# A change to a kernel

A Trainium2 kernel in raw Bass. Each change is traced through the code before it is run; then its result is given, and at the end why.

## The inputs

From the reference program:

~~~python
D_MODEL = 2048
BATCH = 1
SEQ = 128
DEPTH = 1
DEC_BATCH = 1
DEC_SEQ = 256
PAST_LEN = 128
GRID_W = 64
N_HEADS = 16
N_KV_HEADS = 4
HEAD_DIM = D_MODEL // N_HEADS
Q_WIDTH = N_HEADS * HEAD_DIM
KV_WIDTH = N_KV_HEADS * HEAD_DIM
HY_WIDTH = D_MODEL // 2
HY_SHORT_K = 3
HY_EMB_DIM = 33
HY_FILTER_HIDDEN = 64
HY_FAST_DECAY = 0.3
HY_SLOW_DECAY = 1.5
HY_DECAY_TARGET = 1e-2
N_BRANCH = 2
IN_WIDTH = Q_WIDTH + 2 * KV_WIDTH + 3 * HY_WIDTH + N_BRANCH * D_MODEL
N_EXPERTS = 16
EXPERT_FF = D_MODEL // 2
CAPACITY_FACTOR = 2
Q_BLOCK = 128
ROPE_THETA = 10000.0
NORM_EPS = 1e-6
kernel_name = 'hybrid_diffusion_attn_hyena_ec_step'
~~~

The reference program's inputs, by name, type and shape:

~~~text
x_prompt: float32 [1, 128, 2048]
x_sample: float32 [1, 256, 2048]
cache_k_ctx: float32 [1, 1, 128, 4, 128]
cache_v_ctx: float32 [1, 1, 128, 4, 128]
c: float32 [1, 2048]
c_ctx: float32 [2048]
w_ada: float32 [1, 2048, 12288]
b_ada: float32 [1, 12288]
g_pre_mix: float32 [1, 2048]
g_post_mix: float32 [1, 2048]
g_pre_ffn: float32 [1, 2048]
g_post_ffn: float32 [1, 2048]
w_in: float32 [1, 2048, 10240]
q_norm_g: float32 [1, 128]
k_norm_g: float32 [1, 128]
w_attn_o: float32 [1, 2048, 2048]
hy_conv_w: float32 [1, 3, 3072]
hy_conv_b: float32 [1, 3072]
hy_f1_w: float32 [1, 33, 64]
hy_f1_b: float32 [1, 64]
hy_sin_freq: float32 [1, 64]
hy_f2_w: float32 [1, 64, 64]
hy_f2_b: float32 [1, 64]
hy_f3_w: float32 [1, 64, 2048]
hy_skip: float32 [1, 1024]
w_hy_o: float32 [1, 1024, 2048]
w_out: float32 [1, 2048, 2048]
w_router: float32 [1, 2048, 16]
w_exp_gate: float32 [1, 16, 2048, 1024]
w_exp_up: float32 [1, 16, 2048, 1024]
w_exp_down: float32 [1, 16, 1024, 2048]
~~~

## The kernel

This version passes the check below. Parts that the changes do not touch are left out, as marked.

~~~python
from contextlib import ExitStack
import math
import numpy as np
import concourse.bass as bass
from concourse import mybir
F32 = mybir.dt.float32
ALU = mybir.AluOpType
ACT = mybir.ActivationFunctionType
AX_X = mybir.AxisListType.X
ds = bass.ds
P = 128
D = 2048
KT = D // P
NC_ = 512
HK = 8
TC, TL = 128, 256
T = TC + TL
TH = T // 2
MT = T // P
SEG = ((0, TC), (TC, T))
NH, NKV, HD = 16, 4, 128
# ... lines 22 to 24 left out
HYT = HYW // P
HYH = HYT // 2
PAIRS = range(2, 12)
PAST = 128
NE = 16
FF = D // 2
CAPC, CAPL = 2 * TC // NE, 2 * TL // NE
SLOTS = CAPC + CAPL
EPS = 1e-6
# ... lines 34 to 44 left out
NE1 = 6
NE2 = NE - NE1
SHIFT1, SCALE1, GATE1, SHIFT2, SCALE2, GATE2 = range(6)
C_COND, C_BADA, C_GPRE1, C_GPOST1, C_GPRE2, C_GPOST2, C_CW, C_CB, C_SKIP = 0, 32, 128, 144, 160, 176, 192, 264, 288
N_COLS = 296
T_ID, T_SEL2, T_SEL16, T_SLOT = 0, 128, 130, 146
N_TABS = 178
def paired(k):
    return slice(2 * P * (k // 2) + k % 2, 2 * P * (k // 2 + 1), 2)
def build(nc, x_prompt, x_sample, cache_k, cache_v, cols, w_ada, w_in_first, w_in, qk_g, w_attn_o, f1_w, f_vec, f2_w,
# ... lines 55 to 57 left out
    with ctx:
        def sb(name, n):
            return ctx.enter_context(nc.sbuf_tensor(name, [P, n], F32))
        def sem(name):
            return ctx.enter_context(nc.semaphore(name))
        def view(t, off, *dims):
            n = int(np.prod(dims))
            v = t[:, off:off + n]
            if len(dims) == 1:
                return v
            names = "abcd"[:len(dims)]
            return v.rearrange(f"p ({' '.join(names)}) -> p {' '.join(names)}",
                               **{k: d for k, d in zip(names[1:], dims[1:])})
        ring_t = sb("ring", 4 * HK * NC_)
        RA, RB, RC = sb("RA", MT * D), sb("RB", MT * D), sb("RC", MT * D)
        RE, RF, RG = sb("RE", 2 * MT * D), sb("RF", 3072), sb("RG", 2048)
        KC = sb("KC", N_COLS + N_TABS)
        MODS = sb("MODS", 192 + 64 + 64)
        SM = sb("SM", 184)
        XX = sb("XX", 3840)
        ring = view(ring_t, 0, 4, HK, NC_)
# ... lines 79 to 85 left out
        ident = KC[:, N_COLS + T_ID:N_COLS + T_ID + P]
        sel2 = KC[:, N_COLS + T_SEL2:N_COLS + T_SEL2 + 2]
        sel16 = KC[:, N_COLS + T_SEL16:N_COLS + T_SEL16 + 16]
        slot_no = KC[:, N_COLS + T_SLOT:N_COLS + T_SLOT + 32]
        mod = view(MODS, 0, 96, 2)
        amp = view(MODS, 192, 2, KT, 2)
# ... lines 92 to 98 left out
        res = view(RA, 0, MT, D)
# ... lines 100 to 108 left out
        rT = view(RC, 0, KT, T)
# ... lines 110 to 127 left out
        mix = view(RE, 0, MT, D)
        wr_amp = view(RG, 1024, 2, KT, 32)
        wr_shift = view(XX, 3072, 2, KT, NE)
        wr_sum, b_row = view(XX, 3584, 2 * NE), view(XX, 3616, 2, NE)
        g_rows = view(RE, 8192, 2, D)
        xeT = view(RE, 0, NE, KT, SLOTS)
# ... lines 134 to 159 left out
        w_t1, w_t2, w_t3 = (view(RB, j * 2048, HK, 2 * P) for j in range(3))
# ... lines 161 to 171 left out
        acc_b = [view(RG, 3 * NC_, NC_), view(RF, 2048, NC_)]
        cond = view(SM, 60, KT, 2)
        halves = picks[:, 30:32]
        rot = view(RG, 1536, 2, 2, HD)
# ... lines 176 to 186 stand in the diff
        neghalf = view(SM, 124, 12)
        rstd = view(SM, 24, 12)
        rstd3 = view(SM, 24, MT, 4)
        mx = view(SM, 36, 2, 3)
# ... lines 191 to 197 stand in the diff
        m8 = view(SM, 12, 8)
        rstd_r, ss_r = view(SM, 48, MT), view(SM, 51, MT)
        PS = ctx.enter_context(nc.psum_tensor("PS", [P, 8, 512], F32))
        HY_B, H0, H1, B_Q0, B_Q, B_S, B_P, B_O = ((4, 5), (2, 3)), (3, 5), (4, 2), 5, 6, (0, 1), (0, 1), 6
        B_T, B_TR1 = (0, 1, 6, 7), (4, 6, 0)
# ... lines 203 to 209 left out
        def bank(b, n=512, off=0, p0=0, p1=P):
            return PS[p0:p1, b, off:off + n]
        def sums_of(b, p0=0, p1=P):
            return bank(7, P, MODS_AT, p0, p1) if 16 <= b < 20 else bank(6, P, 64, p0, p1)
        landed = [sem(f"landed{j}") for j in range(4)]
        blocks_used = sem("blocks_used")
        out_copied, out_added = sem("out_copied"), sem("out_added")
        hy_tile, qkv_tile, wo_tile = (sem(n) for n in ("hy_tile", "qkv_tile", "wo_tile"))
        unit, unit_read, unit_added, unit_weights, mixed = (
            sem(n) for n in ("unit", "unit_read", "unit_added", "unit_weights", "mixed"))
# ... lines 220 to 229 left out
        means, roots = sem("means"), sem("roots")
# ... lines 231 to 245 left out
        wo_mul, gate_cols, gate_turned, gate_in = (
            sem(n) for n in ("wo_mul", "gate_cols", "gate_turned", "gate_in"))
        wr_zero, wr_split, b_mm, b_copied = (sem(n) for n in ("wr_zero", "wr_split", "b_mm", "b_copied"))
        res_ready, sumsq3, sumsq_r, tr2, tr2_v, tr2_a = (
            sem(n) for n in ("res_ready", "sumsq3", "sumsq_r", "tr2", "tr2_v", "tr2_a"))
        lg_mm, lg_cp, lg_nat, lg_sub, lg_exp, aff_ready, aff_tr, v_ready, v_tr, sel_ready, sel2_ready = (
            sem(n) for n in ("lg_mm", "lg_cp", "lg_nat", "lg_sub", "lg_exp", "aff_ready", "aff_tr",
                             "v_ready", "v_tr", "sel_ready", "sel2_ready"))
        gat, gat_lv, gat_ca, gat2, gat2_a = (sem(n) for n in ("gat", "gat_lv", "gat_ca", "gat2", "gat2_a"))
# ... lines 255 to 260 left out
            sem(n) for n in ("sumsq4", "diag2_ready", "g2_bc", "g2_used", "y_ready"))
        IN_QKV = 3 * len(PAIRS)
# ... lines 263 to 269 stand in the diff
        N_GA = N_GH + 20
        N_WO = N_GA + 24
        N_EX = N_WO + 8
        def from_ada(n):
            if N_QKV <= n < N_GH:
                return n % 4 >= 2
            if N_GH <= n < N_GA:
                return (n - N_GH) % 5 in (1, 4)
            if N_GA <= n < N_WO:
                return (n - N_GA) % 3 == 2
            return False
# ... lines 281 to 304 left out
        def unit_at(which, p, j):
            return HEAD_UNITS.index((which, p, j)) + 1
# ... lines 307 to 313 stand in the diff
            if n < N_GH:
                return unit_at("qkv", (n - N_QKV) // 4, 6 if n % 4 else 4)
            c, r = (n - N_GH) // 5, (n - N_GH) % 5
            return unit_at("proj", 2 * c + 1, 6) if r == 3 else unit_at("gate", 2 * c + r // 2, 6)
        def by_pe(n):
            return 4 * B_HY + 2 + sum(not from_ada(i) and not by_unit(i) for i in range(N_QKV, n + 1))
        def by_dve(n):
            return 8 + sum(from_ada(i) and not no_load(i) for i in range(N_QKV, n + 1))
        def qkv_at(i):
            return N_QKV + 4 * i
# ... lines 324 to 333 stand in the diff
            return home if home < 8 else (8, 9, 10, 13, 12, 11, 14, 15, 15, 14)[home - 8]
# ... lines 335 to 355 left out
        def _(sp):
# ... lines 357 to 415 left out
            def slot_free(n):
                if N_QKV <= n < N_QKV + 2:
                    sp.wait_ge(unit, unit_at("hyena", 10 + n - N_QKV, 6))
                elif n < N_QKV + 4:
# ... lines 420 to 429 stand in the diff
                    sp.wait_ge(blocks_used, by_pe(n - 4))
# ... lines 431 to 488 left out
            def first_expert():
                for q in range(1, PIECES):
# ... lines 491 to 495 left out
                    elif home in (8, 17):
                        sp.wait_ge(unit, unit_at("out", 3, 3))
                    elif home == 9:
                        sp.wait_ge(unit, unit_at("out", 3, 4))
# ... lines 500 to 508 stand in the diff
                            sp.wait_ge(piece_sem(17), before_pieces(17) + 16)
# ... lines 510 to 577 left out
        def _(pe):
            mm, trp = nc.tensor.matmul, nc.tensor.transpose
# ... lines 580 to 602 left out
            def block_in(n):
                pe.wait_ge(landed[n % 4], arrived(n))
# ... lines 605 to 963 left out
            def probabilities(h):
                pe.wait_ge(at_scaled, h + 1)
                for kt in range(3):
                    for qt in range(2):
                        o = kt * 256 + qt * P
                        trp(bank(B_P[o // 512], P, o % 512), prob[:, qt * 384 + kt * P:qt * 384 + (kt + 1) * P], ident)
                trp(bank(B_P[1], P, 256), prob[:, 768:896], ident).then_inc(at_trp, 1)
# ... lines 971 to 1131 left out
            def broadcast_gates(n0, b0, one, ready, done, used):
                for n in (n0, n0 + 1):
# ... lines 1134 to 1136 left out
                    mm(bank(b0 + n % 2), one, diag[:, n % 2, :], start=True, stop=True).then_inc(done, 1)
            def tile_columns(i):
                m = TILES[i]
                for c in range(4):
                    pe.wait_ge(res_ready, 4 * i + c + 1)
                    if i > 0:
                        pe.wait_ge(tr2_a, 4 * (i - 1) + c + 1)
                    elif c >= 2:
                        pe.wait_ge(b_copied, 1)
                    for j in range(4):
                        last = trp(bank(B_T[c], P, j * P), res[:, m, paired(4 * c + j)], ident)
                    last.then_inc(tr2, 1)
            def tile_logits(i):
                m = TILES[i]
# ... lines 1151 to 1175 stand in the diff
                lo, hi = slice(0, 2 * P), slice(2 * P, NC_)
                def part(b, x, w, start):
                    for k in range(HK):
                        last = mm(bank(b, 2 * P), x(k), w(k), start=start and k == 0, stop=k == HK - 1,
                                  skip_group_check=not start)
                    return last
                for j in range(j0, j1):
                    if j == 0:
                        if 0 < q < 3:
                            pe.wait_ge(wo_mul, 4 * q)
                        elif q == 3:
                            block_in(n)
                        last = part(b0, lambda k: mixT[:, k, P:2 * P], lambda k: wa[:, k, lo], True)
                    elif j == 1:
                        if 0 < q < 3:
                            pe.wait_ge(out_added, 3 * q)
                        elif q == 3:
                            block_in(n + 1)
                        last = part(b1, lambda k: mixT[:, HK + k, P:2 * P], lambda k: wb[:, k, lo], True)
                    elif j == 2:
                        pe.wait_ge(forms, 7)
                        pe.wait_ge(unit_weights, IN_OUT + 3 * q + 1)
                        pe.wait_ge(out_copied, 3 * q + 1)
                        last = part(b0, lambda k: w_s2[:, k, :], lambda k: w_t2[:, k, :], False)
                    elif j == 3:
                        pe.wait_ge(out_added, 3 * q + 1)
                        last = part(b1, lambda k: w_s1[:, k, :], lambda k: w_t1[:, k, :], True)
                    elif j == 4:
# ... lines 1204 to 1210 stand in the diff
                    else:
# ... lines 1212 to 1220 stand in the diff
                context_half(q, 1)
# ... lines 1222 to 1271 stand in the diff
                    pe.wait_ge(e_acc, 3 + 12)
                elif k == 8:
# ... lines 1274 to 1276 left out
                    pe.wait_ge(gat2_a, k - 1)
                b, kk, n = 6 + k % 2, paired(k), NE2 * CAPL
# ... lines 1279 to 1287 stand in the diff
                for m in range(MT):
                    last = trp(bank(4, P, m * P), sel_cur[:, m, :], ident)
# ... lines 1290 to 1298 left out
            def expert(e, pair=None, turn=None, at=3, rest=None, gates=False):
                first = at == 0
# ... lines 1301 to 1316 left out
                for i in range(KT // 2):
                    landing(2 * i)
                    landing(2 * i + 1)
                    for k in range(2):
# ... lines 1321 to 1327 stand in the diff
                            for u in range(2):
                                last = mm(bank(n, p0=64 * u, p1=64 * u + SLOTS),
                                          xeT[:, 0, kk, :] if first else x_cur[:, kk, :],
# ... lines 1331 to 1354 left out
                for n in range(2):
                    pe.wait_ge(e_h, e * 2 + (n + 1))
                    for j in range(4):
                        o, src, i_ = bank(2 + n, SLOTS, j * SLOTS), h_s[0:SLOTS, n, paired(j)], \
# ... lines 1359 to 1487 left out
        def _(act):
# ... lines 1489 to 1772 left out
            def row_squares(i):
                m = TILES[i]
                act.wait_ge(res_ready, 4 * i + 4)
                A(sq_scr, res[:, m, :], ACT.Square, accum_out=ss_r[:, m:m + 1]).then_inc(sumsq_r, 1)
                act.drain()
            def columns_copy(i, parts):
                m = TILES[i]
                for c in range(parts):
                    act.wait_ge(tr2, 4 * i + c + 1)
                    A(rT[:, 4 * c:4 * c + 4, m * P:(m + 1) * P], bank(B_T[c]).rearrange("p (k t) -> p k t", k=4),
                      ACT.Copy).then_inc(tr2_a, 1)
# ... lines 1784 to 1786 left out
            def context_squares(q):
                act.wait_ge(wo_tile, q + 1)
                sum_squares(bank(2 + q % 2), q)
            def read_out(q):
                b0, b1, c = 0 if q == 3 else 4, 1 if q == 3 else 5, q * NC_
                for j, (b, m, at) in ((0, (b0, 1, c)), (2, (b0, 1, c + 2 * P)), (3, (b1, 2, c + 2 * P))):
                    act.wait_ge(unit, unit_at("out", q, j))
                    A(mix[:, m, at:at + 2 * P], bank(b, 2 * P), ACT.Copy).then_inc(out_copied, 1)
            def latent_squares(q):
                c = q * NC_
                act.wait_ge(out_added, 3 * q + 3)
                sum_squares(mix[:, 1, c:c + NC_], 4 + q)
                sum_squares(mix[:, 2, c + 2 * P:c + NC_], 8 + q)
# ... lines 1800 to 1827 stand in the diff
            def gathered_rest(k):
                act.wait_ge(gat2, k + 1)
                A(xeT[:, NE1:NE, k, 0:CAPL], bank(6 + k % 2, NE2 * CAPL).rearrange("p (e s) -> p e s", e=NE2),
                  ACT.Identity, bias=mod[:, SHIFT2 * KT + k, 1:2], scale=amp[:, 1, k, 1:2])
                A(xeT[:, NE1:NE, k, CAPL:SLOTS],
                  bank(6 + k % 2, NE2 * CAPC, NE2 * CAPL).rearrange("p (e s) -> p e s", e=NE2),
                  ACT.Identity, bias=mod[:, SHIFT2 * KT + k, 0:1], scale=amp[:, 1, k, 0:1]).then_inc(gat2_a, 1)
            def scatter_matrix(p):
                act.wait_ge(sg_tr, p + 1)
                A(s_cur, bank(4, T), ACT.Copy).then_inc(sc_st, 1)
            def expert(e, odd, turn=None, rest=None, first=False):
# ... lines 1839 to 1841 left out
                for n in range(2):
# ... lines 1843 to 1845 left out
                    A(act_s[0:SLOTS, :], bank(n, p1=SLOTS), ACT.Silu).then_inc(e_silu, 1)
# ... lines 1847 to 1853 left out
                for i in range(2):
                    act.wait_ge(down_done, e * 2 + (i + 1))
                    for u in range(2):
# ... lines 1857 to 1862 stand in the diff
            expert(1, 1, turn=0)
# ... lines 1864 to 1905 left out
        def _(pool):
            g_ = nc.gpsimd
# ... lines 1908 to 1956 left out
            def third_weights(i):
                n = qkv_at(i)
                wa, wb = ring[:, n % 4], ring[:, (n + 1) % 4]
# ... lines 1960 to 1984 left out
            add_units("proj", KT // 2 - 1, 12)
# ... lines 1986 to 1995 stand in the diff
                pool.wait_ge(sg_tr, p)
                g_.tensor_copy(sel_cur, selG[:, :, ds(p, 1), :].rearrange("x m o s -> x m (o s)")).then_inc(sg_cur, 1)
# ... lines 1998 to 2003 left out
            g_.memset(ye[:, :, :], 0.0).then_inc(zeros, 1)
            pool.wait_ge(piece_used, RELEASES + 10)
            g_.memset(selG[:, :, :, :], 0.0).then_inc(zeros, 1)
            pool.wait_ge(sg_ready, MT)
            g_.tensor_copy(sel_cur, selG[:, :, 0, :]).then_inc(sg_cur, 1)
# ... lines 2009 to 2033 left out
        def _(dve):
            V = nc.vector
            ts_, tt, stt = V.tensor_scalar, V.tensor_tensor, V.scalar_tensor_tensor
# ... lines 2037 to 2640 left out
            def of_ring(q):
                n = N_WO + 2 * q
                return ring[:, n % 4], ring[:, (n + 1) % 4]
            def out_weights(q):
                wa, wb = of_ring(q)
                in_ring(N_WO + 2 * q)
                in_ring(N_WO + 2 * q + 1)
# ... lines 2648 to 2666 stand in the diff
                lo, hi = slice(c, c + 2 * P), slice(c + 2 * P, c + NC_)
                if part == 11:
                    dve.wait_ge(unit, unit_at("out", q, 1))
                    dve.wait_ge(out_copied, 3 * q + 1)
                    d, b = mix[:, 1, lo], b1
                elif part == 22:
                    dve.wait_ge(unit, unit_at("out", q, 4))
                    dve.wait_ge(out_copied, 3 * q + 3)
                    d, b = mix[:, 2, hi], b0
                else:
                    dve.wait_ge(unit, unit_at("out", q, 5))
                    dve.wait_ge(out_copied, 3 * q + 2)
                    d, b = mix[:, 1, hi], b1
                tt(d, d, bank(b, 2 * P), ALU.add).then_inc(out_added, 1)
# ... lines 2681 to 2707 left out
            def natural(x):
                return x.rearrange("x (h p j) -> x h p j", p=P, j=2)
            def turned(c, cols_):
                return g_rows[:, c, cols_].rearrange("x (h j p) -> x h p j", p=P, j=2)
# ... lines 2712 to 2723 stand in the diff
                else:
                    dve.wait_ge(sumsq3, done + 3)
                    tt(natural(mix[:, 2, hi]), natural(mix[:, 2, hi]), turned(1, hi), ALU.mult).then_inc(wo_mul, 1)
                    dve.wait_ge(sumsq3, done + 4)
                    tt(natural(mix[:, 2, lo]), natural(bank(0 if q == 3 else 4, 2 * P)), turned(1, lo), ALU.mult).then_inc(wo_mul, 1)
            for q in range(2):
# ... lines 2730 to 2735 left out
                if q > 0:
                    add_out(q, 11)
                fourth_out(q)
                add_out(q, 22)
                add_out(q, 12)
# ... lines 2741 to 2746 stand in the diff
                tt(wr_shift[:, c, :, :], wr[:, :, 0:NE],
                   mod[:, SHIFT2 * KT:(SHIFT2 + 1) * KT, c].unsqueeze(2).to_broadcast([P, KT, NE]), ALU.mult)
            dve.drain()
            for c in range(2):
                V.tensor_reduce(wr_sum[:, c * NE:(c + 1) * NE], wr_shift[:, c, :, :].rearrange("p k e -> p e k"),
                                AX_X, ALU.add).then_inc(wr_split, 1)
            def residual(i):
                m = TILES[i]
                dve.drain()
# ... lines 2756 to 2778 stand in the diff
            dve.wait_ge(xres_in, 32)
            add_out(3, 12)
            gated_out(3, 1)
# ... lines 2782 to 2832 stand in the diff
                   slot_no[:, 0:CAPC].unsqueeze(1).to_broadcast([P, n, CAPC]), ALU.is_equal)
            def selection_l(e0, e1):
                n = e1 - e0
                for t in range(2):
                    tt(selL[:, t, e0:e1, :], vsel[:, AT[1 + t], e0:e1].unsqueeze(2).to_broadcast([P, n, CAPL]),
                       slot_no.unsqueeze(1).to_broadcast([P, n, CAPL]), ALU.is_equal)
            def normalised_c(e0, e1, to_c, ready):
                ts_(to_c, selC[:, e0:e1, :].rearrange("p e s -> p (e s)"), rstd_r[:, 0:1], None, ALU.mult).then_inc(ready, 1)
            def normalised_l(e0, e1, to_l, ready):
# ... lines 2842 to 2867 stand in the diff
                    q = slice((2 * i + u) * NC_, (2 * i + u + 1) * NC_)
                    dve.wait_ge(e_sc, pair * 12 + (n + 1))
                    tt(facc[:, m, q], facc[:, m, q], bank(4 + n % 4), ALU.add).then_inc(e_acc, 1)
            def products(e, n):
                dve.wait_ge(e_silu, e * 2 + (n + 1))
                tt(h_s[0:SLOTS, n, :], act_s[0:SLOTS, :], bank(n, p0=64, p1=64 + SLOTS), ALU.mult).then_inc(e_h, 1)
# ... lines 2874 to 2919 left out
            def last_sum(c, m):
                n, cs = MT * c + m, slice(c * NC_, (c + 1) * NC_)
                dve.wait_ge(e_sc, 12 * (NE // 2 - 1) + n + 1)
                tt(facc[:, m, cs], facc[:, m, cs], bank(4 + n % 4), ALU.add).then_inc(e_acc, 1)
            def last_gate(c, m):
                cs = slice(c * NC_, (c + 1) * NC_)
# ... lines 2926 to 3060 left out
~~~

## The check

Each version is built for the chip and then run in the instruction-level simulator with its race detector on. The run must end, and the outputs must be finite and agree with the reference within bounds. A version can fail by a data race, a semaphore race, a deadlock, NaN or inf, wrong values, a read of memory that it has not written, or a refusal by the build. The simulator fills memory that was never written with NaN and refuses most reads of bytes that still belong to an earlier tile.

## Change 1, to the kernel above

~~~diff
--- before.py
+++ after.py
@@ -176,11 +176,12 @@
         wr = view(RG, 0, KT, 32)
         ones = view(RG, 512, P)
         diag = view(RF, 2048, 2, NC_)
-        lgr = view(RG, 512, T)
+        lgr_l, lgr_c = view(RG, 512, TL), view(RG, 768, TC)
         selC = view(RG, 1280, NE, CAPC)
-        sel1L, sel1C = view(RG, 768, 2, NE1 * CAPL), view(RG, 768 + 2 * NE1 * CAPL, NE1 * CAPC)
+        sel1L, sel1C = view(RG, 0, 2, NE1 * CAPL), view(RG, 2 * NE1 * CAPL, NE1 * CAPC)
         sel2C = view(KC, 0, NE2 * CAPC)
-        wk, cum = view(RG, 1280, T), view(RG, 1664, T)
+        wk_l, cum_l = view(RG, 1536, TL), view(RG, 1792, TL)
+        wk_c, cum_c = view(RG, 1024, TC), view(RG, 1152, TC)
         act_s, h_s = view(RF, 1536, NC_), view(RG, 0, 2, NC_)
         diag_y = view(RF, 1536, P)
         ss, ss_out = view(SM, 0, 12), view(SM, 0, 16)
@@ -191,7 +192,7 @@
         nb = view(SM, 42, 2, 3)
         rs = view(SM, 48, 2, 3)
         ri = view(SM, 54, 2, 3)
-        AT = (1, 0, 2)
+        AT = (2, 0, 1)
         TILES = (1, 2, 0)
         aff, vsel = view(SM, 56, 4, NE), view(SM, 136, MT, NE)
         smx = view(SM, 20, MT)
@@ -263,7 +264,7 @@
         IN_HEADS = IN_QKV + 2 * len(SEVEN)
         IN_GA = IN_HEADS + 5 * KT // 2
         IN_OUT = IN_GA + 4 * KT // 2
-        MEAN_QK, MEAN_OUT, MEAN_ROUTER, MEAN_Y = 1, 6, 9, 10
+        MEAN_QK, MEAN_OUT, MEAN_ROUTER, MEAN_Y = 1, (6, 7, 9), (8, 10), 11
         B_HY = ADA_A // 2
         N_QKV = 4 * (B_HY + 6)
         N_GH = N_QKV + 24
@@ -307,7 +308,7 @@
         def sum_at(which, p, c):
             return HEAD_SUMS.index((which, p, c)) + 1
         def by_unit(n):
-            return qkv_at(3) <= n < N_GA and not from_ada(n) or N_WO <= n < N_WO + 6
+            return qkv_at(3) <= n < N_GA and not from_ada(n) or N_WO <= n < N_WO + 4
         def last_unit(n):
             if n >= N_WO:
                 return unit_at("out", (n - N_WO) // 2, 6 if n % 2 else 4)
@@ -324,10 +325,10 @@
         QKV_ORDER = (4, 5, 0, 1, 2, 3)
         RING_A, RING_B, RING = [0, 1, 2, 3], [4, 5, 6, 7], [0, 1, 2, 3, 4, 5, 6, 7]
         SUMS, LATENT, CONTEXT, AHEAD, SELS, OUTS, FORMS = [8, 9, 10], [11], [12], [13], [14, 15], [16], [17]
-        HOMES = AHEAD + RING_A + SUMS[:1] + FORMS + SUMS[1:] + LATENT + RING_B + CONTEXT + SELS + OUTS + \
-            AHEAD + RING_A + SUMS + LATENT + RING_B + CONTEXT + SELS + \
-            FORMS + AHEAD + RING_A + LATENT + RING_B + CONTEXT + \
-            FORMS + AHEAD + RING_A + LATENT + CONTEXT + FORMS + AHEAD + RING + RING
+        HOMES = AHEAD + SUMS[:1] + FORMS + SUMS[1:] + LATENT + RING_A + RING_B + CONTEXT + SELS + OUTS + \
+            AHEAD + SUMS + LATENT + RING_A + RING_B + CONTEXT + SELS + \
+            FORMS + AHEAD + LATENT + RING_A + RING_B + CONTEXT + \
+            FORMS + AHEAD + LATENT + RING_A + CONTEXT + FORMS + AHEAD + RING + RING
         def home_of(e, q):
             return HOMES[e * PIECES + q] if e < 3 else q % 8
         def sem_of(home):
@@ -420,10 +421,10 @@
                     sp.wait_ge(ada_used, 7 + n - (N_QKV + 2))
                 elif from_ada(n - 4):
                     sp.wait_ge(ada_used, by_dve(n - 4))
-                elif n - 4 == N_WO + 6:
-                    sp.wait_ge(blocks_used, by_pe(N_WO - 1) + 1)
-                elif n - 4 == N_WO + 7:
-                    sp.wait_ge(wo_tile, 4)
+                elif n - 4 >= N_WO + 4 and n % 2 == 0:
+                    sp.wait_ge(blocks_used, by_pe(N_WO - 1) + (n - N_WO) // 2 - 3)
+                elif n - 4 >= N_WO + 4:
+                    sp.wait_ge(wo_tile, (n - N_WO) // 2 - 1)
                 elif by_unit(n - 4):
                     sp.wait_ge(unit, last_unit(n - 4))
                 else:
@@ -500,9 +501,9 @@
                     elif home == 10:
                         sp.wait_ge(unit, unit_at("out", 3, 6))
                     elif home == 11:
-                        sp.wait_ge(wo_mul, 15)
+                        sp.wait_ge(wo_mul, 14)
                     elif home == 12:
-                        sp.wait_ge(wo_mul, 16)
+                        sp.wait_ge(res_ready, 4 * MT)
                     else:
                         sp.wait_ge(lg_mm, MT)
                         if home == 14:
@@ -1151,25 +1152,30 @@
                 pe.wait_ge(tr2_a, min(4 * i + 4, 10))
                 if i == 2:
                     pe.wait_ge(tr2_v, 2)
+                else:
+                    pe.wait_ge(wo_mul, 11)
+                    pe.wait_ge(out_added, 9)
                 for k in range(KT):
                     g = k % 4
-                    last = mm(bank(2, P, m * P, p0=32 * g, p1=32 * g + 32), wr_amp[:, min(m, 1), k, :],
+                    last = mm(bank(2 if i == 2 else 4, P, i % 2 * P, p0=32 * g, p1=32 * g + 32), wr_amp[:, min(m, 1), k, :],
                               rT[:, k, m * P:(m + 1) * P], start=k < 4, stop=k >= KT - 4)
                 last.then_inc(lg_mm, 1)
-            def context_half(q, h):
+            def context_half(q, h, k0=0, k1=HK):
                 n = N_WO + 2 * q + h
-                block_in(n)
-                if q == 0:
-                    pe.wait_ge(mixed, KT + HK * (h + 1))
-                elif h == 0 and q >= 2:
-                    pe.wait_ge(wo_mul, 4 * (q - 2) + 1)
-                for k in range(HK):
+                if k0 == 0:
+                    block_in(n)
+                    if q == 0:
+                        pe.wait_ge(mixed, KT + HK * (h + 1))
+                    elif h == 0 and q >= 2:
+                        pe.wait_ge(wo_mul, 4 * (q - 2) + 1)
+                for k in range(k0, k1):
                     last = mm(bank(2 + q % 2), mixT[:, h * HK + k, 0:P], ring[:, n % 4, k, :],
-                              start=h == 0 and k == 0, stop=h == 1 and k == HK - 1)
-                if h:
-                    last.then_inc(wo_tile, 1)
-                elif q == 3:
-                    last.then_inc(blocks_used, 1)
+                              start=h == 0 and k == 0, stop=h == 1 and k == HK - 1, skip_group_check=k0 > 0)
+                if k1 == HK:
+                    if h:
+                        last.then_inc(wo_tile, 1)
+                    elif q >= 2:
+                        last.then_inc(blocks_used, 1)
             def out_units(q, j0, j1):
                 n, b0, b1 = N_WO + 2 * q, 0 if q == 3 else 4, 1 if q == 3 else 5
                 wa, wb = ring[:, n % 4], ring[:, (n + 1) % 4]
@@ -1204,7 +1210,7 @@
                         pe.wait_ge(unit_weights, IN_OUT + 3 * q + 2)
                         pe.wait_ge(out_copied, 3 * q + 2)
                         last = part(b0, lambda k: mixT[:, k, 2 * P:T],
-                                    (lambda k: w_t3[:, k, :]) if q == 3 else (lambda k: wa[:, k, hi]), False)
+                                    (lambda k: w_t3[:, k, :]) if q >= 2 else (lambda k: wa[:, k, hi]), False)
                     elif j == 5:
                         pe.wait_ge(out_copied, 3 * q + 3)
                         last = part(b1, lambda k: w_s4[:, k, :], lambda k: wb[:, k, hi], False)
@@ -1212,9 +1218,44 @@
                         pe.wait_ge(unit_weights, IN_OUT + 3 * q + 3)
                         pe.wait_ge(out_added, 3 * q + 2)
                         last = part(b0, lambda k: mixT[:, HK + k, 2 * P:T],
-                                    (lambda k: w_t2[:, k, :]) if q == 3 else (lambda k: wb[:, k, lo]), False)
+                                    (lambda k: w_t2[:, k, :]) if q >= 2 else (lambda k: wb[:, k, lo]), False)
                     last.then_inc(unit, 1)
-            for q in range(3):
+            def idle_products(n):
+                for _ in range(n):
+                    mm(bank(7, TL), ident, res[:, 0, 0:TL], start=True, stop=True)
+            def natural_logits(g):
+                pe.wait_ge(lg_cp, g + 1)
+                for t in range(1 if g else 2):
+                    last = mm(bank(3 if g else 5, NE, t * NE), (lgr_c if g else lgr_l)[:, t * P:(t + 1) * P], sel16,
+                              start=True, stop=True)
+                last.then_inc(lg_nat, 1)
+            def affinities_turned(g):
+                pe.wait_ge(aff_ready, g + 1)
+                for t in range(1 if g else 2):
+                    last = trp(bank(2 if g else 4, P, t * P, p1=NE), aff[:, 2 if g else t, :], ident)
+                last.then_inc(aff_tr, 1)
+            def slots_turned(g):
+                pe.wait_ge(v_ready, g + 1)
+                for t in range(1 if g else 2):
+                    last = trp(bank(3 if g else 5, NE, t * NE), (cum_c if g else cum_l)[0:NE, t * P:(t + 1) * P],
+                               ident[0:NE, 0:NE])
+                last.then_inc(v_tr, 1)
+            def gather_latents(k):
+                if k == 0:
+                    pe.wait_ge(sel_ready, 2)
+                elif k >= 2:
+                    pe.wait_ge(gat_lv, k - 1)
+                for t in range(2):
+                    last = mm(bank(4 + k % 2, NE1 * CAPL), res[:, 1 + t, paired(k)], sel1L[:, t, :],
+                              start=t == 0, stop=t == 1)
+                last.then_inc(gat, 1)
+            def gather_context(k):
+                if k == 0:
+                    pe.wait_ge(sel_ready, 3)
+                elif k >= 2:
+                    pe.wait_ge(gat_ca, k - 1)
+                mm(bank(2 + k % 2, NE1 * CAPC), res[:, 0, paired(k)], sel1C, start=True, stop=True).then_inc(gat, 1)
+            for q in range(2):
                 context_half(q, 0)
                 if q == 0:
                     ada_sums(23)
@@ -1222,50 +1263,43 @@
                 if q == 0:
                     pe.wait_ge(sums_read, 16)
                     trp(bank(6, P, 64), sums, ident).then_inc(cols_done, 1)
-                    out_units(0, 0, 2)
-                if q == 2:
-                    pe.wait_ge(wr_split, 2)
-                    mm(bank(6, 2 * NE), ones, wr_sum, start=True, stop=True).then_inc(b_mm, 1)
-                out_units(q, 0 if q else 2, 4)
-                out_units(q, 4, 7)
+                out_units(q, 0, 7)
+            out_units(2, 0, 7)
+            pe.wait_ge(wr_split, 2)
+            mm(bank(6, 2 * NE), ones, wr_sum, start=True, stop=True).then_inc(b_mm, 1)
             out_units(3, 0, 7)
-            context_half(3, 0)
+            context_half(2, 0)
             tile_columns(0)
-            context_half(3, 1)
+            context_half(2, 1, 0, 2)
             tile_columns(1)
+            context_half(2, 1, 2, 4)
             tile_logits(0)
-            tile_columns(2)
+            context_half(2, 1, 4, 5)
             tile_logits(1)
-            tile_logits(2)
-            def idle_products(n):
-                for _ in range(n):
-                    mm(bank(7, TL), ident, res[:, 0, 0:TL], start=True, stop=True)
-            pe.wait_ge(lg_cp, 1)
-            for m in range(MT):
-                last = mm(bank(3, NE, m * NE), lgr[:, m * P:(m + 1) * P], sel16, start=True, stop=True)
-            last.then_inc(lg_nat, 1)
-            idle_products(4)
-            pe.wait_ge(aff_ready, 1)
-            for t in range(2):
-                last = trp(bank(4, P, t * P, p1=2 * NE), aff[:, 2 * t:2 * t + 2, :].rearrange("p a e -> p (a e)"), ident)
-            last.then_inc(aff_tr, 1)
-            idle_products(11)
-            pe.wait_ge(v_ready, 1)
-            for t in range(2):
-                last = trp(bank(5, 2 * NE, t * 2 * NE), cum[0:2 * NE, t * P:(t + 1) * P], ident[0:2 * NE, 0:2 * NE])
-            last.then_inc(v_tr, 1)
-            def gather(k):
-                if k >= 2:
-                    pe.wait_ge(gat_lv, k - 1)
-                    pe.wait_ge(gat_ca, k - 1)
-                b, kk, n = 4 + k % 2, paired(k), NE1 * CAPL
-                if k == 0:
-                    pe.wait_ge(sel_ready, 2)
-                for t in range(2):
-                    mm(bank(b, n), res[:, 1 + t, kk], sel1L[:, t, :], start=t == 0, stop=t == 1)
-                if k == 0:
-                    pe.wait_ge(sel_ready, 3)
-                mm(bank(2 + k % 2, NE1 * CAPC), res[:, 0, kk], sel1C, start=True, stop=True).then_inc(gat, 1)
+            context_half(2, 1, 5, 7)
+            natural_logits(0)
+            context_half(2, 1, 7, HK)
+            context_half(3, 0, 0, 3)
+            affinities_turned(0)
+            context_half(3, 0, 3, HK)
+            context_half(3, 1, 0, 2)
+            slots_turned(0)
+            context_half(3, 1, 2, HK)
+            for k in range(KT):
+                gather_latents(k)
+                if k == 6:
+                    tile_columns(2)
+                elif k == 8:
+                    tile_logits(2)
+                elif k == 10:
+                    natural_logits(1)
+                elif k == 13:
+                    affinities_turned(1)
+            idle_products(2)
+            slots_turned(1)
+            idle_products(2)
+            gather_context(0)
+            gather_context(1)
             def gather_rest(k):
                 if k == 0:
                     pe.wait_ge(sel2_ready, 3)
@@ -1279,9 +1313,6 @@
                 for t in range(2):
                     mm(bank(b, n), res[:, 1 + t, kk], selL[:, t, NE1:NE, :], start=t == 0, stop=t == 1)
                 mm(bank(b, NE2 * CAPC, n), res[:, 0, kk], sel2C, start=True, stop=True).then_inc(gat2, 1)
-            idle_products(3)
-            gather(0)
-            gather(1)
             def scatter_matrix(p):
                 pe.wait_ge(e_acc, p * 12 + 3)
                 pe.wait_ge(sg_cur, p + 1)
@@ -1321,7 +1352,7 @@
                         kk = 2 * i + k
                         if first:
                             if kk + 2 < KT:
-                                gather(kk + 2)
+                                gather_context(kk + 2)
                             pe.wait_ge(gat_lv, kk + 1)
                             pe.wait_ge(gat_ca, kk + 1)
                         for n in range(2):
@@ -1800,28 +1831,30 @@
                 act.wait_ge(unit, unit_at("out", q, 6))
                 sum_squares(bank(0 if q == 3 else 4, 2 * P), 12 + q)
             act.wait_ge(out_done, 32)
-            for q in range(3):
-                context_squares(q)
+            for q in range(4):
+                if q < 2:
+                    context_squares(q)
                 read_out(q)
                 latent_squares(q)
                 if q == 0:
                     act.wait_ge(wr_zero, 1)
                     act.dma_start(wr, w_router).then_inc(wr_in, 16)
-            read_out(3)
-            latent_squares(3)
             row_squares(0)
             columns_copy(0, 4)
             row_squares(1)
+            columns_copy(1, 4)
+            act.wait_ge(lg_mm, 2)
+            A(lgr_l, bank(4, TL), ACT.Copy).then_inc(lg_cp, 1)
+            context_squares(2)
+            act.wait_ge(lg_sub, 1)
+            A(aff[:, 0:2, :], aff[:, 0:2, :], ACT.Exp).then_inc(lg_exp, 1)
             context_squares(3)
-            columns_copy(1, 4)
-            columns_copy(2, 2)
-            row_squares(2)
-            act.wait_ge(lg_mm, MT)
-            A(lgr, bank(2, T), ACT.Copy).then_inc(lg_cp, 1)
-            act.wait_ge(lg_sub, 1)
-            A(aff[:, 0:MT, :], aff[:, 0:MT, :], ACT.Exp).then_inc(lg_exp, 1)
+            def gathered_latents(k):
+                act.wait_ge(gat, k + 1)
+                A(xeT[:, 0:NE1, k, 0:CAPL], bank(4 + k % 2, NE1 * CAPL).rearrange("p (e s) -> p e s", e=NE1),
+                  ACT.Identity, bias=mod[:, SHIFT2 * KT + k, 1:2], scale=amp[:, 1, k, 1:2]).then_inc(gat_lv, 1)
             def gathered(k):
-                act.wait_ge(gat, k + 1)
+                act.wait_ge(gat, KT + k + 1)
                 A(xeT[:, 0:NE1, k, CAPL:SLOTS],
                   bank(2 + k % 2, NE1 * CAPC).rearrange("p (e s) -> p e s", e=NE1),
                   ACT.Identity, bias=mod[:, SHIFT2 * KT + k, 0:1], scale=amp[:, 1, k, 0:1]).then_inc(gat_ca, 1)
@@ -1857,6 +1890,18 @@
                         last = A(ye[64 * odd:64 * odd + SLOTS, 2 * i + u, :],
                                  bank(2 + i, p0=64 * u, p1=64 * u + SLOTS), ACT.Copy)
                     last.then_inc(e_yc, 1)
+            for k in range(KT):
+                gathered_latents(k)
+                if k == 4:
+                    row_squares(2)
+                elif k == 6:
+                    columns_copy(2, 2)
+                elif k == 8:
+                    act.wait_ge(lg_mm, MT)
+                    A(lgr_c, bank(2, TC), ACT.Copy).then_inc(lg_cp, 1)
+                elif k == 11:
+                    act.wait_ge(lg_sub, 2)
+                    A(aff[:, 2, :], aff[:, 2, :], ACT.Exp).then_inc(lg_exp, 1)
             for k in range(KT):
                 gathered(k)
             expert(0, 0, first=True)
@@ -1986,10 +2031,12 @@
             pool.wait_ge(mod3_read, 1)
             g_.memset(ones, 1.0).then_inc(wr_zero, 1)
             for i, m in enumerate(TILES):
-                pool.wait_ge(means, MEAN_OUT + i + 1)
+                pool.wait_ge(means, MEAN_OUT[i] + 1)
                 g_.tensor_tensor(rstd[:, m:m + 1], smx[:, m:m + 1], neghalf[:, m:m + 1], ALU.pow).then_inc(roots, 1)
-            pool.wait_ge(means, MEAN_ROUTER + 1)
-            g_.tensor_tensor(rstd_r, ss_r, neghalf[:, 0:MT], ALU.pow).then_inc(roots, 1)
+                if i > 0:
+                    pool.wait_ge(means, MEAN_ROUTER[i - 1] + 1)
+                    ms = slice(0, 1) if i == 2 else slice(1, MT)
+                    g_.tensor_tensor(rstd_r[:, ms], ss_r[:, ms], neghalf[:, ms], ALU.pow).then_inc(roots, 1)
             pool.wait_ge(gat_lv, KT)
             pool.wait_ge(gat_ca, KT)
             def pair_selection(p):
@@ -2648,19 +2695,27 @@
                 if q > 0:
                     dve.wait_ge(unit, unit_at("out", q - 1, 3))
                 tt(w_t1, wa[:, :, 2 * P:NC_], wa[:, :, 0:2 * P], ALU.subtract)
-                dve.drain()
+                if q < 3:
+                    second_out(q)
+            def second_out(q):
+                wb = of_ring(q)[1]
+                dve.drain()
+                if q == 3:
+                    dve.wait_ge(unit, unit_at("out", 2, 6))
                 tt(w_t2, wb[:, :, 2 * P:NC_], w_t1, ALU.subtract).then_inc(unit_weights, 1)
             def third_out(q):
                 wa, wb = of_ring(q)
-                if q < 3:
+                if q < 2:
                     dve.wait_ge(wo_tile, q + 1)
-                tt(w_t3 if q == 3 else wa[:, :, 2 * P:NC_], wb[:, :, 2 * P:NC_], wa[:, :, 2 * P:NC_], ALU.subtract)\
+                elif q == 3:
+                    dve.wait_ge(unit, unit_at("out", 2, 4))
+                tt(w_t3 if q >= 2 else wa[:, :, 2 * P:NC_], wb[:, :, 2 * P:NC_], wa[:, :, 2 * P:NC_], ALU.subtract)\
                     .then_inc(unit_weights, 1)
             def fourth_out(q):
                 wa, wb = of_ring(q)
-                dve.wait_ge(unit, unit_at("out", q, 2 if q == 3 else 1))
-                dve.drain()
-                tt(w_t2 if q == 3 else wb[:, :, 0:2 * P], wb[:, :, 0:2 * P], w_t2, ALU.subtract)\
+                dve.wait_ge(unit, unit_at("out", q, 2 if q >= 2 else 1))
+                dve.drain()
+                tt(w_t2 if q >= 2 else wb[:, :, 0:2 * P], wb[:, :, 0:2 * P], w_t2, ALU.subtract)\
                     .then_inc(unit_weights, 1)
             def add_out(q, part):
                 b0, b1, c = 0 if q == 3 else 4, 1 if q == 3 else 5, q * NC_
@@ -2712,12 +2767,12 @@
             def gated_out(q, m):
                 lo, hi = slice(q * NC_, q * NC_ + 2 * P), slice(q * NC_ + 2 * P, (q + 1) * NC_)
                 qs = slice(q * NC_, (q + 1) * NC_)
-                done = 4 * q + (0 if q < 3 else -1)
+                done = (0, 4, 7, 10)[q]
                 if m == 0:
-                    dve.wait_ge(sumsq3, 4 * q + 1 if q < 3 else 16)
+                    dve.wait_ge(sumsq3, (1, 5, 15, 16)[q])
                     if q == 0:
                         dve.wait_ge(gate_in, 32)
-                    tt(natural(mix[:, 0, qs]), natural(bank(2 + q % 2)), turned(0, qs), ALU.mult).then_inc(wo_mul, 1)
+                    tt(turned(0, qs), natural(bank(2 + q % 2)), turned(0, qs), ALU.mult).then_inc(wo_mul, 1)
                 elif m == 1:
                     dve.wait_ge(sumsq3, done + 2)
                     tt(natural(mix[:, 1, qs]), natural(mix[:, 1, qs]), turned(1, qs), ALU.mult).then_inc(wo_mul, 1)
@@ -2741,6 +2796,7 @@
                 gated_out(q, 1)
                 gated_out(q, 2)
             out_weights(2)
+            third_out(2)
             dve.wait_ge(wr_in, 16)
             for c in range(2):
                 tt(wr_amp[:, c, :, :], wr[:, :, :], amp[:, 1, :, c].unsqueeze(2).to_broadcast([P, KT, 32]), ALU.mult)
@@ -2756,23 +2812,29 @@
                 V.tensor_reduce(smx[:, m:m + 1], ss_out[:, 4 * m:16 if m == 2 else 4 * m + 4], AX_X, ALU.add)
                 dve.drain()
                 ts_(smx[:, m:m + 1], smx[:, m:m + 1], 0.25 / D, EPS, ALU.mult, ALU.add).then_inc(means, 1)
-                dve.wait_ge(roots, MEAN_OUT + i + 1)
+                dve.wait_ge(roots, MEAN_OUT[i] + 1)
                 for c in range(4):
                     cs = slice(c * NC_, (c + 1) * NC_)
-                    stt(out=res[:, m, cs], in0=mix[:, m, cs], scalar=rstd[:, m:m + 1], in1=res[:, m, cs],
-                        op0=ALU.mult, op1=ALU.add).then_inc(res_ready, 1)
+                    if m:
+                        last = stt(out=res[:, m, cs], in0=mix[:, m, cs], scalar=rstd[:, m:m + 1], in1=res[:, m, cs],
+                                   op0=ALU.mult, op1=ALU.add)
+                    else:
+                        for h in range(2):
+                            r = natural(res[:, 0, cs])[:, h]
+                            last = stt(out=r, in0=turned(0, cs)[:, h], scalar=rstd[:, 0:1], in1=r,
+                                       op0=ALU.mult, op1=ALU.add)
+                    last.then_inc(res_ready, 1)
+            add_out(2, 11)
+            fourth_out(2)
+            add_out(2, 22)
+            out_weights(3)
+            add_out(2, 12)
+            gated_out(2, 1)
+            gated_out(2, 2)
+            second_out(3)
+            third_out(3)
             dve.wait_ge(b_mm, 1)
             V.tensor_copy(b_row[:, :, :], bank(6, 2 * NE).rearrange("p (c e) -> p c e", c=2)).then_inc(b_copied, 1)
-            third_out(2)
-            gated_out(2, 0)
-            add_out(2, 11)
-            fourth_out(2)
-            out_weights(3)
-            add_out(2, 22)
-            add_out(2, 12)
-            third_out(3)
-            gated_out(2, 1)
-            gated_out(2, 2)
             add_out(3, 11)
             fourth_out(3)
             add_out(3, 22)
@@ -2782,51 +2844,52 @@
             gated_out(3, 2)
             residual(0)
             residual(1)
-            gated_out(3, 0)
-            residual(2)
-            for c in range(2, 4):
-                dve.wait_ge(tr2, 8 + c + 1)
-                V.tensor_copy(rT[:, 4 * c:4 * c + 4, 0:P], bank(B_T[c]).rearrange("p (k t) -> p k t", k=4))\
-                    .then_inc(tr2_v, 1)
-            dve.wait_ge(sumsq_r, MT)
-            ts_(ss_r, ss_r, 1.0 / D, EPS, ALU.mult, ALU.add).then_inc(means, 1)
-            V.memset(aff[:, MT, :], -1.0)
-            dve.wait_ge(roots, MEAN_ROUTER + 1)
-            dve.wait_ge(lg_nat, 1)
-            for m in range(MT):
-                stt(out=aff[:, AT[m], :], in0=PS[:, 3, m * NE:(m + 1) * NE], scalar=rstd_r[:, m:m + 1],
-                    in1=b_row[:, min(m, 1), :], op0=ALU.mult, op1=ALU.add)
-            dve.drain()
-            real = aff[:, 0:MT, :]
-            def over_experts(v):
-                return v.unsqueeze(2).to_broadcast([P, MT, NE])
-            V.tensor_reduce(smx, real, AX_X, ALU.max)
-            dve.drain()
-            tt(real, real, over_experts(smx), ALU.subtract).then_inc(lg_sub, 1)
-            dve.wait_ge(lg_exp, 1)
-            dve.drain()
-            V.tensor_reduce(smx, real, AX_X, ALU.add)
-            dve.drain()
-            V.reciprocal(smx, smx)
-            dve.drain()
-            tt(real, real, over_experts(smx), ALU.mult).then_inc(aff_ready, 1)
-            dve.wait_ge(aff_tr, 1)
-            for r in range(CAPL // 8):
-                n = 2 * NE if r < CAPC // 8 else NE
-                src = bank(4, TL, p1=n) if r == 0 else wk[0:n, 0:TL]
-                V.max(m8[0:n, :], src)
-                dve.drain()
-                V.match_replace(wk[0:n, 0:TL], m8[0:n, :], src, -1.0)
-                dve.drain()
-            w2, c2 = wk[0:2 * NE, 0:TL], cum[0:2 * NE, 0:TL]
-            ts_(w2, w2, 0.0, None, ALU.is_lt)
-            dve.drain()
-            V.tensor_tensor_scan(c2, w2, w2, 0.0, ALU.add, ALU.max)
-            dve.drain()
-            tt(c2, c2, w2, ALU.mult).then_inc(v_ready, 1)
-            dve.wait_ge(v_tr, 1)
-            V.tensor_copy(vsel[:, :, :], PS[:, 5, 0:MT * NE].rearrange("p (m e) -> p m e", e=NE))
-            dve.drain()
+            def router_mean(g):
+                ms = slice(0, 1) if g else slice(1, MT)
+                dve.wait_ge(sumsq_r, MT if g else 2)
+                ts_(ss_r[:, ms], ss_r[:, ms], 1.0 / D, EPS, ALU.mult, ALU.add).then_inc(means, 1)
+            def probabilities(g):
+                n, first = (1, 0) if g else (2, 1)
+                real, top = aff[:, AT[first]:AT[first] + n, :], smx[:, 0:n]
+                def over_experts(v):
+                    return v.unsqueeze(2).to_broadcast([P, n, NE])
+                dve.wait_ge(roots, MEAN_ROUTER[g] + 1)
+                dve.wait_ge(lg_nat, g + 1)
+                for t in range(n):
+                    m = first + t
+                    stt(out=aff[:, AT[m], :], in0=PS[:, 3 if g else 5, t * NE:(t + 1) * NE], scalar=rstd_r[:, m:m + 1],
+                        in1=b_row[:, min(m, 1), :], op0=ALU.mult, op1=ALU.add)
+                dve.drain()
+                V.tensor_reduce(top, real, AX_X, ALU.max)
+                dve.drain()
+                tt(real, real, over_experts(top), ALU.subtract).then_inc(lg_sub, 1)
+                dve.wait_ge(lg_exp, g + 1)
+                dve.drain()
+                V.tensor_reduce(top, real, AX_X, ALU.add)
+                dve.drain()
+                V.reciprocal(top, top)
+                dve.drain()
+                tt(real, real, over_experts(top), ALU.mult).then_inc(aff_ready, 1)
+            def chosen(g):
+                n, cap, wk, cum, first = (TC, CAPC, wk_c, cum_c, 2) if g else (TL, CAPL, wk_l, cum_l, 0)
+                w, c = wk[0:NE, :], cum[0:NE, :]
+                dve.wait_ge(aff_tr, g + 1)
+                for r in range(cap // 8):
+                    src = bank(2 if g else 4, n, p1=NE) if r == 0 else w
+                    V.max(m8[0:NE, :], src)
+                    dve.drain()
+                    V.match_replace(w, m8[0:NE, :], src, -1.0)
+                    dve.drain()
+                ts_(w, w, 0.0, None, ALU.is_lt)
+                dve.drain()
+                V.tensor_tensor_scan(c, w, w, 0.0, ALU.add, ALU.max)
+                dve.drain()
+                tt(c, c, w, ALU.mult).then_inc(v_ready, 1)
+                dve.wait_ge(v_tr, g + 1)
+                tiles = 1 if g else 2
+                V.tensor_copy(vsel[:, first:first + tiles, :],
+                              PS[:, 3 if g else 5, 0:tiles * NE].rearrange("p (m e) -> p m e", e=NE))
+                dve.drain()
             def selection_c(e0, e1):
                 n = e1 - e0
                 tt(selC[:, e0:e1, :], vsel[:, AT[0], e0:e1].unsqueeze(2).to_broadcast([P, n, CAPC]),
@@ -2842,26 +2905,34 @@
                 for t in range(2):
                     ts_(to_l(t), selL[:, t, e0:e1, :].rearrange("p e s -> p (e s)"), rstd_r[:, 1 + t:2 + t], None,
                         ALU.mult).then_inc(ready, 1)
+            router_mean(0)
+            probabilities(0)
+            gated_out(2, 0)
+            chosen(0)
             selection_l(0, NE1)
             dve.drain()
             normalised_l(0, NE1, lambda t: sel1L[:, t, :], sel_ready)
+            selection_l(NE1, NE)
+            gated_out(3, 0)
+            residual(2)
+            for c in range(2, 4):
+                dve.wait_ge(tr2, 8 + c + 1)
+                V.tensor_copy(rT[:, 4 * c:4 * c + 4, 0:P], bank(B_T[c]).rearrange("p (k t) -> p k t", k=4))\
+                    .then_inc(tr2_v, 1)
+            router_mean(1)
+            probabilities(1)
+            chosen(1)
             selection_c(0, NE1)
             dve.drain()
             normalised_c(0, NE1, sel1C, sel_ready)
+            selection_c(NE1, NE)
+            dve.drain()
             def gated(m):
                 s, o, n = (selC[:, :, :], CAPL, CAPC) if m == 0 else (selL[:, m - 1, :, :], 0, CAPL)
                 for u in range(2):
                     last = tt(selG[:, m, :, 64 * u + o:64 * u + o + n], s[:, u:NE:2, :],
                               aff[:, AT[m], u:NE:2].unsqueeze(2).to_broadcast([P, NE // 2, n]), ALU.mult)
                 last.then_inc(sg_ready, 1)
-            for k in range(KT):
-                dve.wait_ge(gat, k + 1)
-                ts_(xeT[:, 0:NE1, k, 0:CAPL], bank(4 + k % 2, NE1 * CAPL).rearrange("p (e s) -> p e s", e=NE1),
-                    amp[:, 1, k, 1:2], mod[:, SHIFT2 * KT + k, 1:2], ALU.mult, ALU.add).then_inc(gat_lv, 1)
-                if k == 1:
-                    selection_c(NE1, NE)
-                    selection_l(NE1, NE)
-                    dve.drain()
             def accumulate(pair, i, m, t):
                 for u in range(2):
                     n = 2 * t + u
~~~

### Trace

1. The hunks, in order.
   - Views: `lgr`, `wk` and `cum` split into `_l` and `_c` in RG, and `sel1L`/`sel1C` move to RG 0.
   - `AT` becomes (2, 0, 1). `MEAN_*` is renumbered (semaphores `means`, `roots`).
   - `by_unit` now ends at `N_WO + 4`. `HOMES` is reordered. `slot_free` and the home 11/12 waits change (`blocks_used`, `wo_tile`, `wo_mul`, `res_ready`).
   - PE: latent logits go to bank 4, `context_half` gains `k0, k1`, units of q >= 2 read `w_t3`/`w_t2`, and gathers split by stream. The main order becomes units 0, 1, 2, 3 and then `context_half(2, ..)` and `(3, ..)`.
   - ACT: context squares of q 2 and 3 come late, and ACT takes over the latent gather copies (`gat_lv`).
   - Pool: roots are taken per group.
   - DVE: `second_out` is split off, the context product is written to `turned(0, qs)`, and routing is done per group.

2. RG ranges. CAPC is 16 and CAPL is 32. `sel1L` is 0..384, `sel1C` 384..480, `lgr_l` 512..768, `lgr_c` 768..896, `wk_c` 1024..1152, `cum_c` 1152..1280, `selC` 1280..1536, `wk_l` 1536..1792 and `cum_l` 1792..2048. `wr_amp` is 1024..2048, its c=0 half 1024..1536 and its c=1 half 1536..2048. Does `wk_l` destroy live weights? It is written after `aff_tr` 1, behind `tile_logits(1)`, and only `tile_logits(2)` remains, which reads the c=0 half. `wk_c` is written after `aff_tr` 2, behind `tile_logits(2)`. `ones` (512..640) is read by the `b_mm` matmul, and `lgr_l` is written after `lg_mm` 2, later in PE order. Both overlays close.

3. RE. `xeT[:, 0:NE1]` covers 0..4608, which overlaps `mix` rows 0 and 1 and part of row 2. The first latent gather copies (k = 0..4) can now run before `residual(2)`. The context product goes to `turned(0, qs)`, inside RE 8192..10240, and `residual(2)` reads it there through `turned(0, cs)[:, h]`, against `natural(res...)[:, h]`, both [P, 128, 2]. Latent `mix` rows are last read in `residual(0)` and `residual(1)`, before `sel_ready` 2. This closes.

4. Counters.
   - `means`: residual(0) gives 7, residual(1) gives 8, router_mean(0) gives 9, residual(2) gives 10, router_mean(1) gives 11. Pool waits 7, 8, 9, 10, 11 in that order.
   - `sumsq3`: q0 gives 1..4, q1 gives 5..8, the latents of q2 9..11, those of q3 12..14, then the contexts 15 and 16. `done = (0, 4, 7, 10)` and `(1, 5, 15, 16)` match.
   - `wo_mul`: 8 after q1, 11 after `gated_out(2, 2)`, 14 after `gated_out(3, 2)`, then 15 and 16.
   - `gat`: latents 1..16, contexts 17..32, with `KT + k + 1` on ACT. All agree.

5. Cycle check. PE `context_half(2, 1, 7, HK)` follows `natural_logits(0)`, which needs `lg_cp` 1. ACT gives that before `context_squares(2)`. DVE needs `sumsq3` 15 only after `probabilities(0)`. ACT waits for `lg_mm` 3 after its copy k=8, and PE issues `tile_logits(2)` after gather 8. ACT waits for `lg_sub` 2 after copy 11, while `natural_logits(1)` follows gather 10 and needs only `gat_lv` 9. Gather 13 needs `gat_lv` 12, given before that ACT wait. No cycle appears.

6. PSUM. Bank 4 is taken by `tile_logits(0)` after `wo_mul` 11 and `out_added` 9, the last DVE reads of banks 4 and 5 for q=2. The second logits group's start clears bits but not data, as the Trainium skill's PSUM page states, and the first group is complete. Gathers into banks 4 and 5 start after `sel_ready` 2, behind the `vsel` copy. Closed for banks 4 and 5.

7. Ring blocks at the new PE order. The old sequence for q=2 began with `context_half(2, 0)`, whose `block_in(n)` waited for block `N_WO + 4`, and its second half waited for `N_WO + 5`. Both calls stood before `out_units(2, 0, 4)`. The new sequence is `for q in range(2)` and then `out_units(2, 0, 7)`, with `context_half(2, 0)` only after `out_units(3, 0, 7)`. Who waits now for the blocks of q=2?
   - In `out_units`, j == 0 reads `if 0 < q < 3: pe.wait_ge(wo_mul, 4 * q)` and `elif q == 3: block_in(n)`. For q=2 only the first runs: `wo_mul` 8. Then `part(b0, ..., lambda k: wa[:, k, lo], True)` reads `ring[:, n % 4]` with n = N_WO + 4.
   - j == 1 waits for `out_added` 6 and reads `wb[:, k, lo]`, block N_WO + 5, again without `block_in`.

8. Could another wait imply the landing? `wo_mul` 8 is the last increment of `gated_out(1, 2)`. `out_weights(2)`, which calls `in_ring(N_WO + 4)` and `in_ring(N_WO + 5)`, comes after it in DVE order, so neither 8 nor `out_added` 6 carries it. The first wait on DVE work behind those `in_ring` calls is `unit_weights, IN_OUT + 3 * q + 1`, at j == 2, after both reads. The last `block_in` on PE was for N_WO + 3, on another landed semaphore value. On SP the DMA of N_WO + 4 waits for `unit_at("out", 0, 4)`, and that of N_WO + 5 for `unit_at("out", 0, 6)`. Those order the DMA after old readers, not before the new one. The definition of `out_units` is printed whole up to these reads, so no hidden wait fits inside it.

9. Consequence. The DMA write of ring slot `(N_WO + 4) % 4` and the PE read of that slot have no path between them. The DMA page of the Trainium skill gives the completion semaphore as the only sign that data has landed. If the transfer is early in practice, values come out right, but the accesses stay unordered and the detector has the pair. The DVE side of q=2 is safe because `out_weights(2)` waits through `in_ring`.

10. Remaining places. `third_out(2)` writes `w_t3` after `out_weights(2)`, and `third_out(3)` waits for `unit_at("out", 2, 4)`, the reader. `second_out(3)` waits for `unit_at("out", 2, 6)`, the last reader of `w_t2`. `fourth_out(2)` waits for unit 2. Expert pieces reusing ring slots: N_WO+8 waits for `blocks_used` +1, +9 for `wo_tile` 3, +10 for +2, +11 for `wo_tile` 4, each behind its last PE reader. These close.

11. Weighing. Counters and overlays hold. The fault found is the lost `block_in` ahead of `out_units(2, 0, 7)`, and it is unordered on every schedule for j = 0 and j = 1. The forecast is a data race on the ring between the weight DMA and the PE read. Wrong values would need the DMA to be late, which is less likely to be seen first.

Verdict before the run: it fails with a data race (chance of passing: 5 in 100).

### Result

The version failed with a data race.

~~~text
RaceCondition: Single-core race (core 0)
READ(ring) without proper synchronization with prior op WRITE(ring) that updates landed0 to 448, but this READ only waited on landed0 >= 432. The prior op is SDMA packets on HWDGE queue of SP (qSPDynamicHW) engines 0,1,2,3,4,5,6,7,8,9,10,11,12,13,14,15 (#115 on engine 0).
Prior Instruction I-270 :  SP DMACopy wait:S[unit]>=208 out=[dt.float32@ring_set:[[16384, 128], [1, 4096]]] in=[dt.float32@in_w_out_set+2097152:[[4096, 128], [1, 4096]]] queue=qSPDynamicHW mode=Copy oob_is_err=True cce_op=AluOpType.bypass single_packet=False ant_dge_precooked=True  update:S[landed0]+=16
Current Instruction I-4818 :  PE Matmult wait:S[wo_mul]>=8 out=[dt.float32@PS_set+2048:[[4096, 128], [1, 256]]] in=[dt.float32@ring_set:[[16384, 128], [1, 256]], dt.float32@RC_set+128:[[6144, 128], [1, 128]]] start_tensor_calc=True stop_tensor_calc=False tile_size=(128, 128) tile_position=(0, 0) 
~~~

## Why change 1 failed

Another version passed the same check. Against the failing version:

~~~diff
--- before.py
+++ after.py
@@ -1170,7 +1170,7 @@
                         pe.wait_ge(wo_mul, 4 * (q - 2) + 1)
                 for k in range(k0, k1):
                     last = mm(bank(2 + q % 2), mixT[:, h * HK + k, 0:P], ring[:, n % 4, k, :],
-                              start=h == 0 and k == 0, stop=h == 1 and k == HK - 1, skip_group_check=k0 > 0)
+                              start=h == 0 and k == 0, stop=h == 1 and k == HK - 1)
                 if k1 == HK:
                     if h:
                         last.then_inc(wo_tile, 1)
@@ -1189,13 +1189,13 @@
                     if j == 0:
                         if 0 < q < 3:
                             pe.wait_ge(wo_mul, 4 * q)
-                        elif q == 3:
+                        if q >= 2:
                             block_in(n)
                         last = part(b0, lambda k: mixT[:, k, P:2 * P], lambda k: wa[:, k, lo], True)
                     elif j == 1:
                         if 0 < q < 3:
                             pe.wait_ge(out_added, 3 * q)
-                        elif q == 3:
+                        if q >= 2:
                             block_in(n + 1)
                         last = part(b1, lambda k: mixT[:, HK + k, P:2 * P], lambda k: wb[:, k, lo], True)
                     elif j == 2:
~~~

In `out_units`, j == 0 guards the ring with `if 0 < q < 3: pe.wait_ge(wo_mul, 4 * q)` and `elif q == 3: block_in(n)`. For q = 2 only `wo_mul` 8 is waited. Before the change `context_half(2, 0)` and `context_half(2, 1)` ran first, and their `block_in(n)` covered both blocks. The change moves them behind `out_units(3, 0, 7)`, so nothing on PE waits for `N_WO + 4` before the j == 0 read.

The message fits. The DMA offset 2097152 is 4 × 524288, thus block 4 of the output weights. I-4818 writes PS+2048, which is bank 4, reads `ring`, and waits only for `S[wo_mul]>=8`. PE had last waited for `landed0` 432, block `N_WO`, while this block brings 448.

The repair's `if q >= 2: block_in(n)` cures it, and the same line for `block_in(n + 1)` cures the j == 1 read, which the message does not name. The rule comes from the message and from the Trainium skill's DMA page: only the full completion count says that data has landed. A chip is exposed too, since PE could multiply by the slot's older block if the transfer were late. How often is not run.

The trace in hindsight. The forecast was right. Step 7 decided it, by asking who waits for the q = 2 blocks after the reorder, and step 8 excluded `wo_mul` and `out_added` as substitutes.

Step 5 is false in "needs only `gat_lv` 9": `natural_logits(1)` begins with `pe.wait_ge(lg_cp, g + 1)`, so it also needs `lg_cp` 2. ACT gives that after its copy k == 8, so there is still no cycle.

The result settles step 9's doubt for the j == 0 pair. The j == 1 pair is likely, and the passing version guards it as well. The passing run supports steps 2 to 5 and 10, which found no further fault.

To carry over. When a reorder moves the first reader of a DMA-filled slot, check that the new first reader on that engine waits for that block's own landed count, or for another engine's work issued behind such a wait. A wait on another engine's work from before that engine's own wait for the block does not carry it.
